# A change to a kernel

A Trainium2 kernel in raw Bass. Each change is traced through the code before it is run; then its result is given, and at the end why.

## The inputs

From the reference program:

~~~python
D_MODEL = 1024
BATCH = 1
SEQ = 1024
DEPTH = 1
DEC_BATCH = 1
DEC_SEQ = 64
PAST_LEN = 2048
CHUNK = 64
Q_BLOCK = 128
EPS = 1e-6
NEG_INF = -1e30
SSM_WIDTH = D_MODEL // 2
SSM_GROUP = 16
SSM_GROUPS = SSM_WIDTH // SSM_GROUP
SSM_STATE = 64
DT_MIN = 0.001
DT_MAX = 0.1
N_HEADS = 8
HEAD_DIM = 64
ATTN_WIDTH = N_HEADS * HEAD_DIM
IDX_HEADS = 8
IDX_DIM = 32
IDX_WEIGHT_SCALE = (IDX_HEADS * IDX_DIM) ** -0.5
TOPK_MAX = 256
N_GROUPS = 4
EXPERTS_PER_GROUP = 4
N_EXPERTS = N_GROUPS * EXPERTS_PER_GROUP
EXPERT_DIM = 256
TOP_K_IN_GROUP = 2
IN_SPLITS = (SSM_WIDTH, ATTN_WIDTH, HEAD_DIM, HEAD_DIM, IDX_HEADS * IDX_DIM, IDX_DIM, IDX_HEADS, D_MODEL, D_MODEL)
IN_WIDTH = sum(IN_SPLITS)
IN_OFFSETS = tuple(int(o) for o in np.cumsum(IN_SPLITS)[:-1])
kernel_name = 'chunk_causal_s5_dsa_hmoe_step'
~~~

The reference program's inputs, by name, type and shape:

~~~text
x_prompt: float32 [1, 1024, 1024]
x_sample: float32 [1, 64, 1024]
cache_k: float32 [1, 1, 2048, 64]
cache_v: float32 [1, 1, 2048, 64]
cache_kidx: float32 [1, 1, 2048, 32]
state_ssm_re: float32 [1, 1, 32, 64]
state_ssm_im: float32 [1, 1, 32, 64]
c_prompt: float32 [1, 1024]
c_sample: float32 [1, 1024]
w_ada: float32 [1, 1024, 6144]
b_ada: float32 [1, 6144]
w_in: float32 [1, 1024, 3496]
ssm_a_re: float32 [1, 32, 64]
ssm_a_im: float32 [1, 32, 64]
ssm_log_dt: float32 [1, 32]
ssm_b_re: float32 [1, 32, 64, 16]
ssm_b_im: float32 [1, 32, 64, 16]
ssm_c_re: float32 [1, 32, 16, 64]
ssm_c_im: float32 [1, 32, 16, 64]
ssm_d: float32 [1, 512]
w_glu: float32 [1, 512, 2048]
q_gain: float32 [1, 64]
k_gain: float32 [1, 64]
kidx_gain: float32 [1, 32]
w_attn_out: float32 [1, 512, 1024]
w_out: float32 [1, 1024, 1024]
w_route_group: float32 [1, 1024, 4]
b_route_group: float32 [1, 4]
w_route_expert: float32 [1, 1024, 16]
b_route_expert: float32 [1, 16]
w_gate: float32 [1, 16, 1024, 256]
w_up: float32 [1, 16, 1024, 256]
w_down: float32 [1, 16, 256, 1024]
~~~

## The kernel

This version passes the check below. Parts that the changes do not touch are left out, as marked.

~~~python
import math
from contextlib import ExitStack
import concourse.bass as bass
from concourse import mybir
F32 = mybir.dt.float32
BF16 = mybir.dt.bfloat16
I32 = mybir.dt.int32
U32 = mybir.dt.uint32
ALU = mybir.AluOpType
ACT = mybir.ActivationFunctionType
AX = mybir.AxisListType
P = 128
D = 1024
KD = D // P
SEQ, DEC = 1024, 64
NT = SEQ + DEC
# ... lines 17 to 20 left out
NS = PAST + DEC
# ... lines 22 to 26 left out
G, ST, J = 32, 64, 16
PAIR = G // 2
T = 8
NCH = SEQ // T
SCH = DEC // T
COLS = NCH + 1 + SCH + 1
# ... lines 33 to 41 left out
def rows_of(t):
    return P if t < PT else DEC
class Chain:
    def __init__(self, engine, sem):
        self.engine, self.sem, self.n = engine, sem, 0
# ... lines 47 to 52 left out
def constants(nc, m, A):
    made = m.sem("constants_made")
    with nc.Block() as block:
        @block.gpsimd
        def _(pool):
            step = Chain(pool, made)
            step(nc.gpsimd.memset(m.ident[:, :], 0.0))
            step(nc.gpsimd.affine_select(out=m.ident[:, :], in_=m.ident[:, :], compare_op=ALU.not_equal,
# ... lines 61 to 65 left out
def adaln_and_norm(nc, m, A):
    with ExitStack() as ctx:
        sb = lambda name, shape: ctx.enter_context(nc.sbuf_tensor(name, shape, F32))
# ... lines 69 to 82 left out
        c_in, c_t, c_s, ps, rowc, colt, colc = (m.sem("ad_" + k) for k in (
            "c_loaded", "c_transposed", "c_silu", "psum_ready", "rows_copied", "columns_transposed", "columns_copied"))
# ... lines 85 to 87 left out
        with nc.Block() as block:
# ... lines 89 to 109 left out
            def _(pe):
                pe.wait_ge(c_in, 48)
                nc.tensor.transpose(m.ps[:, 7, 0:2 * KD], c16[:, :], m.ident[0:2 * KD, 0:2 * KD]).then_inc(c_t, 1)
# ... lines 113 to 120 left out
                for j in range(2 * KD):
                    i = nc.tensor.transpose(m.ps[:, 6, 2 * j:2 * j + 2], row[0:2, j * P:(j + 1) * P], m.ident[0:2, 0:2])
                i.then_inc(colt, 1)
                for t in range(TILES):
# ... lines 125 to 131 left out
                    for k in range(KD):
                        i = nc.tensor.transpose(m.ps[:, 4 + 2 * (t % 2) + k // 4, (k % 4) * P:(k % 4) * P + r],
                                                x[0:r, t, k * P:(k + 1) * P], m.ident[0:r, 0:r])
# ... lines 135 to 187 left out
def project(nc, m, A, O):
    with ExitStack() as ctx:
        sb = lambda name, shape: ctx.enter_context(nc.sbuf_tensor(name, shape, F32))
# ... lines 191 to 203 left out
        nr, tr, ev, chain = (m.sem("pj_" + n) for n in ("normalised", "transposed", "evacuated", "dve_chain"))
        up, ue, red = (m.sem("pj_" + n) for n in ("u_psum", "u_copied", "reduced"))
# ... lines 206 to 208 left out
        with nc.Block() as block:
            @block.sync
            def _(sp):
# ... lines 212 to 227 left out
                sp.wait_ge(ue, TILES)
                sp.dma_start(m.us_dram, m.us[:, :]).then_inc(qst, 16)
# ... lines 230 to 235 left out
            def _(pe):
                def transposes(t):
# ... lines 238 to 241 left out
                    for j in range(8):
# ... lines 243 to 245 left out
                        i = nc.tensor.transpose(m.ps[:, 6 + j // 4, (j % 4) * P:(j % 4) * P + r], src, m.ident[0:r, 0:r])
                    i.then_inc(tr, 1)
                pe.wait_ge(gl, 48)
                nc.tensor.transpose(m.ps[0:HD, 7, 0:2], gqr[:, :], m.ident[0:2, 0:2]).then_inc(gqt, 1)
                pe.wait_ge(gqe, 1)
                pe.wait_ge(wl, 48)
                for t in range(TILES):
# ... lines 253 to 262 left out
                    if t >= 2:
                        pe.wait_ge(ue, t - 1)
                    for k in range(KD):
                        lhs = m.hT[:, k, t:SEQ:T] if t < T else m.hT[:, k, SEQ:NT]
                        i = nc.tensor.matmul(m.ps[0:r, 4 + t % 2, :], lhs, w[:, k, 0:512], start=k == 0, stop=k == KD - 1)
                    i.then_inc(up, 1)
# ... lines 269 to 272 left out
            def _(act):
# ... lines 274 to 276 left out
                for t in range(TILES):
# ... lines 278 to 294 left out
                    act.wait_ge(up, t + 1)
                    src = m.ps[0:r, 4 + t % 2, :]
                    if t < T:
                        i = nc.scalar.copy(m.u[:, :, t, :], src.rearrange("c (g j) -> c g j", j=J))
                    else:
                        i = nc.scalar.copy(m.us[:, :], src)
                    i.then_inc(ue, 1)
            @block.vector
            def _(dve):
                step = Chain(dve, chain)
# ... lines 305 to 316 left out
                for t in range(TILES):
# ... lines 318 to 325 left out
                    nc.vector.tensor_scalar(ms[:, 9:10], ss[:, 9:10], 1.0 / ID, EPS, ALU.mult, ALU.add).then_inc(msr, 1)
                    dve.wait_ge(rtr, t + 1)
                    step(nc.vector.reciprocal(rs, rt))
                    if t >= 2:
                        dve.wait_ge(tr, t - 1)
                        dve.wait_ge(kst[t % 2], 32 * (t // 2))
                    row = tok[0:r, t % 2, :]
                    nc.vector.tensor_tensor(qn[0:r, t % 2, :].rearrange("p (h d) -> p h d", d=HD),
                                            row[:, 0:512].rearrange("p (h d) -> p h d", d=HD),
                                            bc(rs[:, 0:8], 2, HD), ALU.mult)
                    nc.vector.scalar_tensor_tensor(kk[0:r, t % 2, :, :], bc(row[:, K0:K0 + HD], 1, 2), rs[:, 8:9],
                                                   bc(gk[0:r, :], 1, 2), ALU.mult, ALU.mult)
                    nc.vector.scalar_tensor_tensor(ki4[0:r, t % 2, :, :], bc(row[:, KI0:KI0 + ID], 1, 4), rs[:, 9:10],
                                                   bc(gki[0:r, :], 1, 4), ALU.mult, ALU.mult)
                    nc.vector.tensor_scalar(m.wi[0:r, t, :], row[:, WI0:WI0 + IH], (IH * ID) ** -0.5, None, ALU.mult)
                    vd = m.v[:, t, :] if t < PT else m.vs[0:DEC, CB, :]
                    nc.vector.tensor_copy(vd, row[:, V0:V0 + HD]).then_inc(nr, 1)
                    if t:
                        evacuate(t - 1)
                evacuate(PT)
def cache_keys(nc, m, A):
    with ExitStack() as ctx:
        sb = lambda name, shape: ctx.enter_context(nc.sbuf_tensor(name, shape, F32))
        ck = sb("ck_k", [P, CB, HD])
        cki = sb("ck_ki", [P, CB, ID])
        kk = sb("ck_kk", [P, CB, 2, HD])
        ki4 = sb("ck_ki4", [P, CB, 4, ID])
        zs = sb("ck_z", [DEC, 512])
        ld, dup, tr, ev, zl, zp, ze = (m.sem("ck_" + n) for n in (
            "loaded", "repeated", "transposed", "evacuated", "z_loaded", "z_transposed", "z_copied"))
# ... lines 356 to 365 stand in the diff
                nc.vector.tensor_copy(m.kTs[:, PAST:], m.kT[:, SEQ:NT])
                nc.vector.tensor_copy(m.kiTs[:, PAST:], m.kiT[:, SEQ:NT])
                nc.vector.tensor_copy(kk[:, :, :, :], bc(ck[:, :, :], 2, 2))
                nc.vector.tensor_copy(ki4[:, :, :, :], bc(cki[:, :, :], 2, 4)).then_inc(dup, 1)
                for g in range(2 * CB // 4):
                    dve.wait_ge(tr, g + 1)
                    dst = (m.kTs, m.kiTs)[g // 4][:, (g % 4) * 512:(g % 4 + 1) * 512]
                    nc.vector.tensor_copy(dst, m.ps[:, g % 4, :]).then_inc(ev, 1)
            @block.scalar
            def _(act):
                act.wait_ge(zp, 1)
# ... lines 377 to 386 stand in the diff
                        pe.wait_ge(ev, g - 3)
                    for j in range(4):
                        b = (g % 4) * 4 + j
# ... lines 390 to 395 stand in the diff
ROUND = 1.5 * 2.0 ** 23
PI_BELOW = 3.1415925
class ComplexSteps:
    def __init__(self, nc, step):
        self.nc, self.step = nc, step
    def mul(self, out_re, out_im, a_re, a_im, b_re, b_im, tmp, negate_im=False):
        v, step = self.nc.vector, self.step
        step(v.tensor_tensor(tmp, a_re, b_re, ALU.mult))
        step(v.tensor_tensor(out_re, a_im, b_im, ALU.mult))
        step(v.tensor_tensor(out_re, tmp, out_re, ALU.subtract))
        step(v.tensor_tensor(tmp, a_re, b_im, ALU.mult))
        step(v.tensor_tensor(out_im, a_im, b_re, ALU.mult))
        step(v.tensor_tensor(out_im, tmp, out_im, ALU.add))
        if negate_im:
            step(v.tensor_scalar(out_im, out_im, -1.0, None, ALU.mult))
def ssm_parameters(nc, m, A):
    AC = 256
    ada = range(2 * D // AC, 6 * D // AC)
    wada = A.w_ada.rearrange("(k p) n -> p k n", p=P)
    with ExitStack() as ctx:
        sb = lambda name, shape: ctx.enter_context(nc.sbuf_tensor(name, shape, F32))
        rows = sb("sp_rows", [PAIR, 5, P])
        ldt = sb("sp_logdt", [PAIR, 2])
        prm = sb("sp_prm", [P, 5, PAIR])
        cin = sb("sp_c", [P, 2, 2, P])
        cT = sb("sp_cT", [P, 2, PAIR, J])
        b = sb("sp_b", [P, 2, PAIR, J])
        bb = sb("sp_bb", [P, 2, PAIR, J])
        s = sb("sp_small", [P, 24, PAIR])
        pw = sb("sp_powers", [P, 2, PAIR, T + 1])
# ... lines 426 to 432 stand in the diff
        a1, a2, a3, th, trig = m.sem("sp_dt"), m.sem("sp_decays"), m.sem("sp_adt"), m.sem("sp_angles"), m.sem("sp_trig")
        aw = sb("sp_ada_w", [P, 2, KD, AC])
        ab = sb("sp_ada_b", [1, 2, AC])
        arow = idle[0:2, G * P:G * P + AC]
# ... lines 437 to 444 stand in the diff
        def load_c(engine, j):
            a = (A.ssm_c_re, A.ssm_c_im)[j]
            for q in range(PAIR):
                dst = cin[J * (q % 8):J * (q % 8 + 1), j, q // 8, :].rearrange("j (g p) -> j g p", g=2)
                engine.dma_start(dst, a[2 * q:2 * q + 2].rearrange("g j p -> j g p")).then_inc(lc if j == 0 else lc1, 16)
        def load_mod_weights(engine, i):
            j = ada[i]
            engine.dma_start(aw[:, i % 2, :, :], wada[:, :, j * AC:(j + 1) * AC]).then_inc(awl[i % 2], 16)
            engine.dma_start(ab[:, i % 2, :], A.b_ada[:, j * AC:(j + 1) * AC]).then_inc(awl[i % 2], 16)
        with nc.Block() as block:
            @block.sync
            def _(sp):
                for j, a in enumerate((A.ssm_a_re, A.ssm_a_im)):
                    sp.dma_start(rows[:, j, :], a.rearrange("(q g) p -> q (g p)", g=2)).then_inc(ld, 16)
                for j, a in enumerate((A.state_ssm_re, A.state_ssm_im)):
                    sp.dma_start(rows[:, 2 + j, :], a[0].rearrange("(q g) p -> q (g p)", g=2)).then_inc(ld, 16)
                sp.dma_start(ldt[:, :], A.ssm_log_dt.rearrange("(q g) -> q g", g=2)).then_inc(ld, 16)
                for j, a in enumerate((A.ssm_b_re, A.ssm_b_im)):
                    sp.dma_start(b[:, j, :, :], a.rearrange("(q g) p j -> (g p) q j", g=2)).then_inc(lc, 16)
                load_c(sp, 0)
                sp.dma_start(dd[:, :, :].rearrange("j g i -> j (g i)"),
                             A.ssm_d.rearrange("(o n) -> o n", o=1).broadcast_to([J, 512])).then_inc(lc, 16)
# ... lines 467 to 477 stand in the diff
                nc.gpsimd.memset(m.M[:, :, :], 0.0).then_inc(mz, 1)
            @block.tensor
            def _(pe):
                def mod_chunks(some):
                    for i in some:
                        pe.wait_ge(awl[i % 2], 32 * (i // 2 + 1))
                        if i >= 2:
                            pe.wait_ge(aev, i - 1)
                        for k in range(KD):
                            nc.tensor.matmul(m.ps[0:2, 6 + i % 2, 0:AC], m.cT[:, k, :], aw[:, i % 2, k, :],
                                             start=k == 0, stop=False)
                        nc.tensor.matmul(m.ps[0:2, 6 + i % 2, 0:AC], m.ones[0:1, 0:2], ab[0:1, i % 2, :],
                                         start=False, stop=True).then_inc(aps, 1)
                def input_matrices(some):
                    for x in some:
                        if x == 1:
                            pe.wait_ge(cte, 1)
                        if x >= 6:
                            pe.wait_ge(wev, x - 5)
                        for y in range(4):
                            n = 4 * x + y
                            i = nc.tensor.transpose(m.ps[:, x % 6, P * y:P * (y + 1)],
                                                    wt[:, n // PAIR, n % PAIR, :, :].rearrange("p t j -> p (t j)"), m.ident[:, :])
                        i.then_inc(wps, 1)
                mod_chunks(range(0, 1))
                pe.wait_ge(ldp, 1)
                for j in range(5):
                    i = nc.tensor.transpose(m.ps[:, 0, PAIR * j:PAIR * (j + 1)], rows[:, j, :], m.ident[0:PAIR, 0:PAIR])
                i.then_inc(tr, 1)
                mod_chunks(range(1, 4))
                pe.wait_ge(lc, 16 * (3 + PAIR))
                pe.wait_ge(lc1, 16 * PAIR)
                for j in range(4):
                    i = nc.tensor.transpose(m.ps[:, 1, P * j:P * (j + 1)], cin[:, j // 2, j % 2, :], m.ident[:, :])
                i.then_inc(tr, 1)
                mod_chunks(range(4, 8))
                pe.wait_ge(wtr, 1)
                input_matrices(range(0, 6))
                mod_chunks(range(8, 12))
                pe.wait_ge(bbr, 1)
                input_matrices(range(6, 8))
                pe.wait_ge(wev, 8)
                for x in range(4):
                    if x == 3:
                        pe.wait_ge(kcp, 2)
                    for g in range(8 * x, 8 * x + 8):
                        h = slice(ST * (g % 2), ST * (g % 2 + 1))
                        y = (g % 8) // 2
                        for c in range(2):
                            i = nc.tensor.matmul(m.ps[0:J, (2 * x + g % 2) % 6, P * y:P * (y + 1)], bb[h, c, g // 2, :],
                                                 m.V[h, c, g // 2, 0:T, :].rearrange("p t i -> p (t i)"),
                                                 start=c == 0, stop=c == 1)
                    i.then_inc(kps, 1)
# ... lines 531 to 533 left out
            def _(act):
# ... lines 535 to 540 left out
                nc.scalar.activation(m.r8[:, :], adt, ACT.Exp, scale=float(T)).then_inc(a2, 1)
# ... lines 542 to 555 left out
            def _(dve):
                step = Chain(dve, chain)
# ... lines 558 to 567 left out
                step(v.tensor_scalar(ang8, ang, float(T), None, ALU.mult))
# ... lines 569 to 606 left out
                tv = tmp[:, 0:PAIR * J].rearrange("p (q j) -> p q j", j=J)
                cx.mul(bb[:, 0, :, :], bb[:, 1, :, :], bc(cr, 2, J), bc(ci, 2, J), b[:, 0, :, :], b[:, 1, :, :], tv)
                for q4 in range(4):
                    q = slice(4 * q4, 4 * q4 + 4)
                    tv = tmp[:, 0:4 * T * J].rearrange("p (q t j) -> p q t j", q=4, t=T)
                    rev = pw[:, :, q, T - 1::-1]
                    cx.mul(wt[:, 0, q], wt[:, 1, q], bc(rev[:, 0], 3, J), bc(rev[:, 1], 3, J),
                           bc(bb[:, 0, q, :], 2, T), bc(bb[:, 1, q, :], 2, T), tv)
                v.tensor_copy(s[:, 21, 0:1], wt[:, 0, 0, 0, 0:1]).then_inc(wtr, 1)
# ... lines 616 to 618 left out
                for q4 in range(4):
                    q = slice(4 * q4, 4 * q4 + 4)
                    tv = tmp[:, 0:4 * (T + 1) * J].rearrange("p (q t j) -> p q t j", q=4, t=T + 1)
                    cx.mul(m.V[:, 0, q], m.V[:, 1, q], bc(pr[:, q, :], 3, J), bc(pi[:, q, :], 3, J),
                           bc(cT[:, 0, q, :], 2, T + 1), bc(cT[:, 1, q, :], 2, T + 1), tv, negate_im=True)
                v.tensor_copy(s[:, 22, 0:1], wt[:, 0, 0, 0, 0:1]).then_inc(bbr, 1)
                for x in range(8):
                    dve.wait_ge(wps, x + 1)
                    v.tensor_copy(m.W[:, x // 4, 4 * (x % 4):4 * (x % 4) + 4, :].rearrange("p q n -> p (q n)"),
                                  m.ps[:, x % 6, :]).then_inc(wev, 1)
                tc, ts = m.rot[:, 0, :, :], m.rot[:, 1, :, :]
                v.memset(tc[:, :, 0], 1.0)
                v.memset(ts[:, :, 0], 0.0)
                step(v.tensor_copy(tc[:, :, 1], cs8))
                step(v.tensor_copy(ts[:, :, 1], sn8))
                n = 1
                while n < NCH:
                    tv = tmp[:, 0:PAIR * n].rearrange("p (q n) -> p q n", n=n)
                    cx.mul(tc[:, :, n + 1:2 * n + 1], ts[:, :, n + 1:2 * n + 1], tc[:, :, 1:n + 1], ts[:, :, 1:n + 1],
                           tc[:, :, n:n + 1].broadcast_to([P, PAIR, n]), ts[:, :, n:n + 1].broadcast_to([P, PAIR, n]), tv)
                    n *= 2
                v.tensor_copy(m.rot[:, :, :, S0:COLS], m.rot[:, :, :, 0:COLS - S0])
                step(v.tensor_copy(m.decay[:, :, :], bc(m.r8[:, :], 2, COLS)))
                v.memset(m.decay[:, :, 0], 0.0)
                v.memset(m.decay[:, :, S0], 0.0)
                v.tensor_copy(m.h0[:, :, :], prm[:, 2:4, :])
                i = v.tensor_tensor(dd[:, :, :], dd[:, :, :], bc(m.ident[0:J, 0:J], 1, G), ALU.mult)
                step(i)
                for x in range(8):
                    dve.wait_ge(kps, x // 2 + 1)
                    g0 = 8 * (x // 2) + x % 2
                    v.tensor_copy(ksb[:, g0:min(g0 + 8, G):2, :],
                                  m.ps[0:J, x % 6, :].rearrange("j (g n) -> j g n", n=P)).then_inc(kcp, 1)
                dve.wait_ge(kcp, 8)
                v.tensor_tensor(ksb[:, :, 0:J], ksb[:, :, 0:J], dd[:, :, :], ALU.add).then_inc(kev, 1)
def ssm_scan(nc, m, A, O):
    GQ, PQ = G // 4, PAIR // 4
    with ExitStack() as ctx:
        sb = lambda name, shape: ctx.enter_context(nc.sbuf_tensor(name, shape, F32))
        us = sb("sc_us", [SCH, GQ, T, J])
        uT = sb("sc_uT", [P, 2, GQ, COLS])
# ... lines 660 to 675 stand in the diff
                engine.wait_ge(up, q)
            for g in range(half * GQ // 2, (half + 1) * GQ // 2):
                c = q * P + g * J
                engine.dma_start(us[:, g, :, :], m.us_dram.rearrange("(c s) n -> c s n", s=T)[:, :, c:c + J]).then_inc(usl[half], 16)
        with nc.Block() as block:
            @block.sync
            def _(sp):
                def store_z(q):
                    sp.wait_ge(zte, q + 1)
                    dst = m.z_dram.rearrange("(c t) n -> c t n", t=T)
                    for g in range(GQ):
# ... lines 687 to 694 stand in the diff
                    store_z(q)
# ... lines 696 to 704 stand in the diff
                    load_us(nc.gpsimd, 1, q)
            @block.tensor
            def _(pe):
                def inputs(q):
                    if q:
                        pe.wait_ge(zc, q)
                    for g in range(GQ):
                        src = m.u[:, GQ * q + g, :, :].rearrange("c t j -> c (t j)")
                        nc.tensor.transpose(m.ps[:, g // 4, (g % 4) * P:(g % 4 + 1) * P], src, m.ident[:, :])
                    for half in range(2):
                        pe.wait_ge(usl[half], 16 * GQ // 2 * (q + 1))
                    for g in range(GQ):
                        i = nc.tensor.transpose(m.ps[:, 2, g * SCH:(g + 1) * SCH], us[:, g, :, :].rearrange("c t j -> c (t j)"),
                                                m.ident[0:SCH, 0:SCH])
                    i.then_inc(up, 1)
                    pe.wait_ge(ue, q + 1)
                    for c in range(2):
                        for n in range(PQ):
                            x = PQ * c + n
                            for g in range(2):
                                i = nc.tensor.matmul(
                                    m.ps[ST * g:ST * (g + 1), x // 3, (x % 3) * COLS:(x % 3 + 1) * COLS],
                                    m.W[:, c, PQ * q + n, ST * g:ST * (g + 1)], uT[:, q % 2, 2 * n + g, :], start=True, stop=True)
# ... lines 728 to 734 stand in the diff
                        out = m.ps[:, 3 + g % 2, (g // 2) * P:(g // 2 + 1) * P]
                        nc.tensor.matmul(out, uT[:, q % 2, g, 1:1 + NCH], m.M[:, GQ * q + g, :], start=True, stop=False)
                        for c in range(2):
                            nc.tensor.matmul(out, hh[h, q % 2, c, g // 2, 0:NCH],
                                             m.V[h, c, PQ * q + g // 2, 1:T + 1, :].rearrange("p t i -> p (t i)"),
                                             start=False, stop=c == 1)
                    for g in range(GQ):
                        h = slice(ST * (g % 2), ST * (g % 2 + 1))
                        out = m.ps[:, 5 + g % 2, (g // 2) * SCH:(g // 2 + 1) * SCH]
                        nc.tensor.matmul(out, m.M[:, GQ * q + g, :], uT[:, q % 2, g, S0 + 1:COLS], start=True, stop=False)
                        for c in range(2):
                            i = nc.tensor.matmul(out, m.V[h, c, PQ * q + g // 2, 1:T + 1, :].rearrange("p t i -> p (t i)"),
                                                 hh[h, q % 2, c, g // 2, S0:S0 + SCH], start=False, stop=c == 1)
                    i.then_inc(yp, 1)
                    pe.wait_ge(ye, q + 1)
                    for t in range(T):
                        nc.tensor.transpose(m.ps[:, 3 + t // 4, (t % 4) * P:(t % 4 + 1) * P], y[q][:, t, :], m.ident[:, :])
                    i = nc.tensor.transpose(m.ps[0:GQ * SCH, 5, 0:P], yso[:, :, :].rearrange("p x n -> p (x n)"), m.ident[:, :])
                    i.then_inc(ypt, 1)
                pe.wait_ge(zero, 1)
                inputs(0)
                inputs(1)
                for q in range(4):
                    outputs(q)
                    if q + 2 < 4:
                        inputs(q + 2)
                pe.wait_ge(fin, 1)
                for j in range(4):
                    i = nc.tensor.transpose(m.ps[0:PAIR, 7, j * P:(j + 1) * P], last[:, j, :], m.ident[:, :])
                i.then_inc(fp, 1)
            @block.scalar
            def _(act):
                def inputs(q):
                    act.wait_ge(up, q + 1)
                    for x in range(2):
                        nc.scalar.copy(uT[:, q % 2, 4 * x:4 * x + 4, 1:NCH + 1], m.ps[:, x, :].rearrange("p (g c) -> p g c", g=4))
                    nc.scalar.copy(uT[:, q % 2, :, S0 + 1:COLS],
                                   m.ps[:, 2, 0:GQ * SCH].rearrange("p (g c) -> p g c", g=GQ)).then_inc(ue, 1)
                act.wait_ge(zero, 1)
                inputs(0)
                inputs(1)
                for q in range(4):
                    act.wait_ge(yp, q + 1)
                    for x in range(2):
                        nc.scalar.activation(y[q].rearrange("c t (g i) -> c t g i", i=J)[:, :, x:GQ:2, :],
                                             m.ps[:, 3 + x, :].rearrange("c (g t i) -> c t g i", g=4, t=T), ACT.Gelu_apprx_tanh)
                    nc.scalar.activation(yso[:, :, :], m.ps[:, 5:7, 0:GQ * SCH // 2], ACT.Gelu_apprx_tanh).then_inc(ye, 1)
                    act.wait_ge(ypt, q + 1)
                    for x in range(2):
                        nc.scalar.copy(m.zT[:, q, 0:SEQ].rearrange("p (c t) -> p t c", t=T)[:, 4 * x:4 * x + 4, :],
                                       m.ps[:, 3 + x, :].rearrange("p (t c) -> p t c", t=4))
                    if q >= 2:
                        act.wait_ge(zst[q % 2], 16 * GQ)
                    nc.scalar.copy(yst[:, q % 2, :], m.ps[0:GQ * SCH, 5, 0:P]).then_inc(zte, 1)
# ... lines 789 to 791 left out
            def _(dve):
                step = Chain(dve, chain)
# ... lines 794 to 797 left out
                i.then_inc(zero, 1)
                for q in range(4):
                    dve.wait_ge(zp, q + 1)
# ... lines 801 to 818 left out
                    if q >= 2:
                        dve.wait_ge(yp, q - 1)
# ... lines 821 to 828 left out
                    v.tensor_copy(last[:, 2:4, qs], hh[:, q % 2, :, :, COLS - 1]).then_inc(hr, 1)
                dve.wait_ge(hr, 4)
                v.tensor_copy(last[:, :, 0:1], last[:, :, 0:1]).then_inc(fin, 1)
                dve.wait_ge(fp, 1)
                v.tensor_copy(lastT[:, :, :].rearrange("q a n -> q (a n)"), m.ps[0:PAIR, 7, :]).then_inc(fe, 1)
# ... lines 834 to 836 left out
SC_W = SC_SAMPLE + PAST + DEC
MK_COL = {t: P * sum(j + 1 for j in range(t)) for t in range(PT)}
MK_SAMPLE = P * sum(j + 1 for j in range(PT))
MK_W = MK_SAMPLE + PAST + DEC
def keys_of(t):
    return (P * (t + 1), MK_COL[t]) if t < PT else (PAST + DEC, MK_SAMPLE)
def pieces(n, size=1024):
    return [(k, min(size, n - k)) for k in range(0, n, size)]
def index_scores(nc, m):
    tiles = [PT] + list(SEL)
    units = [(i, t, k, w) for i, t in enumerate(tiles) for k, w in pieces(PAST + DEC if t == PT else P * (t + 1))]
    steps = [(i, t, k, w, h) for i, t, k, w in units for h in range(IH // 2 if t == PT else IH)]
    with ExitStack() as ctx:
        sb = lambda name, shape: ctx.enter_context(nc.sbuf_tensor(name, shape, F32))
# ... lines 851 to 854 left out
        other = sb("ix_other_half", [DEC, PAST + DEC])
        ps, rl, acc, qr, zero, wsl, ol = (m.sem("ix_" + n) for n in (
            "psum", "relu", "added", "queries_ready", "zeroed", "w_sample_loaded", "other_loaded"))
        before = [next(n for n, s in enumerate(steps) if s[0] == i) for i in range(len(tiles))]
        with nc.Block() as block:
            @block.sync
            def _(sp):
                for x in range(2):
                    sp.dma_start(ws[DEC * x:DEC * (x + 1), :], m.wi[0:DEC, PT, IH // 2 * x:IH // 2 * (x + 1)]).then_inc(wsl, 16)
                sp.wait_ge(acc, before[1])
                sp.dma_start(other[:, :], m.sc[DEC:P, SC_SAMPLE:SC_SAMPLE + PAST + DEC]).then_inc(ol, 16)
            @block.gpsimd
            def _(pool):
                nc.gpsimd.memset(qs[:, :, :], 0.0)
                nc.gpsimd.memset(qz[:, :, :, :], 0.0).then_inc(zero, 1)
                pool.wait_ge(zero, 1)
# ... lines 871 to 900 left out
            def _(dve):
                dve.wait_ge(wsl, 32)
                for n, (_, t, k0, w, h) in enumerate(steps):
# ... lines 904 to 913 left out
                    if t < PT and h == IH - 1:
                        nc.vector.memset(m.sc[0:DEC, c + w - DEC:c + w], NEG)
                dve.wait_ge(ol, 16)
                total = m.sc[0:DEC, SC_SAMPLE:SC_SAMPLE + PAST + DEC]
                nc.vector.tensor_tensor(total, total, other[:, :], ALU.add)
SPANS = ((0, 512), (512, 512), (1024, DEC))
def select_keys_and_gates(nc, m, A):
# ... lines 921 to 927 left out
    lists = [(P, SC_COL[t], P * (t + 1), MK_COL[t]) for t in SEL] + [(DEC, SC_SAMPLE, PAST + DEC, MK_SAMPLE)]
    with ExitStack() as ctx:
        sb = lambda name, shape, dt=F32: ctx.enter_context(nc.sbuf_tensor(name, shape, dt))
# ... lines 931 to 937 left out
        hits = sb("tk_hits", [P, PAST + DEC], BF16)
        eq = sb("tk_eq", [P, PAST + DEC])
        pre = sb("tk_pre", [P, PAST + DEC])
# ... lines 941 to 946 left out
        chain, loop, done, dup = m.sem("tk_chain"), m.sem("tk_loop"), m.sem("tk_mask_ready"), m.sem("tk_mask_copied")
        wl, st = ([m.sem(f"gt_{n}{i}") for i in range(2)] for n in ("w_loaded", "stored"))
        ql = m.sem("gt_q_loaded")
        ps, ev, pc = m.sem("gt_psum"), m.sem("gt_from_psum"), m.sem("gt_pool_chain")
        with nc.Block() as block:
            @block.sync
            def _(sp):
# ... lines 954 to 968 left out
                sp.dma_start(m.mask[DEC:P, MK_SAMPLE:MK_W], m.mask[0:DEC, MK_SAMPLE:MK_W]).then_inc(dup, 16)
# ... lines 970 to 1008 left out
            def _(dve):
                step = Chain(dve, chain)
# ... lines 1011 to 1048 left out
                for t in range(2):
                    c = MK_COL[t] + P * (t + 1)
                    i = v.memset(m.mask[0:DEC, c - DEC:c], NEG)
# ... lines 1052 to 1055 left out
def attention(nc, m, A):
# ... lines 1057 to 1066 left out
    with ExitStack() as ctx:
        sb = lambda name, shape, dt=F32: ctx.enter_context(nc.sbuf_tensor(name, shape, dt))
        qb = sb("at_qb", [P, 4, P])
        s = sb("at_s", [P, 3, PAST + DEC])
# ... lines 1071 to 1078 left out
        qz, sp_, sd, mxr, nbr, er, tp, te, pv, oc, rr, otp, ote, osr, osm = (m.sem("at_" + n) for n in (
            "qb_ready", "s_psum", "s_masked", "max_ready", "bias_ready", "exp_ready", "p_transposed", "p_copied",
            "pv_psum", "o_copied", "recip_ready", "o_transposed", "oT_copied", "os_ready", "os_moved"))
        with nc.Block() as block:
            @block.tensor
            def _(pe):
                def scores(u):
                    _, t, h = units[u]
                    for c, (k0, w) in enumerate(chunks[u]):
# ... lines 1088 to 1098 left out
                        i.then_inc(sp_, 1)
                def transposes(u):
                    pe.wait_ge(er, u + 1)
                    for g, bs in enumerate(groups[u]):
# ... lines 1103 to 1105 left out
                        for j, (k, x) in enumerate(bs):
                            i = nc.tensor.transpose(m.ps[0:x, 4 + n % 2, j * P:(j + 1) * P], s[:, u % 3, k:k + x], m.ident[:, :])
# ... lines 1108 to 1118 left out
                def output(p):
# ... lines 1120 to 1125 left out
                    for j in range(4):
                        i = nc.tensor.transpose(m.ps[:, 7, j * P:j * P + r], o[0:r, p % 2, j * P:(j + 1) * P], m.ident[0:r, 0:r])
# ... lines 1128 to 1143 left out
            def _(dve):
# ... lines 1145 to 1162 left out
                for x in range(2):
                    half = slice(HD * x, HD * (x + 1))
                    v.tensor_copy(qb[half, :, DEC * x:DEC * (x + 1)], m.attnT[half, :, SEQ:NT]).then_inc(qz, 1)
                v.memset(sm[:, :], 0.0).then_inc(qz, 1)
                for u, (p, t, h) in enumerate(units):
# ... lines 1168 to 1170 left out
                    for c, (k0, w) in enumerate(chunks[u]):
                        n = c_at[u] + c
                        dve.wait_ge(sp_, n + 1)
# ... lines 1174 to 1211 left out
            def _(sp):
# ... lines 1213 to 1218 left out
                dst = o[0:DEC, 0, :].rearrange("p (j x d) -> p j x d", j=4, x=2)
                for x in range(2):
                    sp.dma_start(dst[:, :, x, :], os_[DEC * x:DEC * (x + 1), :, :]).then_inc(osm, 16)
# ... lines 1222 to 1228 left out
        sb = lambda name, shape: ctx.enter_context(nc.sbuf_tensor(name, shape, F32))
# ... lines 1230 to 1233 left out
        ps, dv, mbl = m.sem("mg_psum"), m.sem("mg_dve_chain"), m.sem("mg_mod_loaded")
# ... lines 1235 to 1270 left out
def output_projection(nc, m, A):
    with ExitStack() as ctx:
        sb = lambda name, shape: ctx.enter_context(nc.sbuf_tensor(name, shape, F32))
# ... lines 1274 to 1282 left out
        pm, dm, pa, sqr, msr, rtr, rcp, hm, hr, tp, te, rp, re, one = (m.sem("op_" + n) for n in (
# ... lines 1284 to 1289 left out
        with nc.Block() as block:
            @block.sync
            def _(sp):
                sp.dma_start(wr[:, :, 0:NG], A.w_route_group.rearrange("(k p) n -> p k n", p=P)).then_inc(wl, 16)
                sp.dma_start(wr[:, :, NG:], A.w_route_expert.rearrange("(k p) n -> p k n", p=P)).then_inc(wl, 16)
                for t in range(TILES + 1):
# ... lines 1296 to 1301 left out
                    if t:
# ... lines 1303 to 1306 left out
                        sp.wait_ge(hr, u + 1)
# ... lines 1308 to 1314 left out
            def _(pe):
# ... lines 1316 to 1324 left out
                def transposes(t):
                    r = rows_of(t)
                    pe.wait_ge(hr, t + 1)
                    if t:
                        pe.wait_ge(te, t)
                    for k in range(KD):
                        i = nc.tensor.transpose(m.ps[:, 4 + k // 4, (k % 4) * P:(k % 4) * P + r],
                                                h2[0:r, t % 2, k * P:(k + 1) * P], m.ident[0:r, 0:r])
# ... lines 1333 to 1351 left out
            def _(pool):
                for t in range(TILES):
# ... lines 1354 to 1358 left out
                    nc.gpsimd.tensor_tensor(h2[0:r, t % 2, :], h2[0:r, t % 2, :], sh2[0:r, int(t == PT), :],
                                            ALU.add).then_inc(hr, 1)
# ... lines 1361 to 1410 left out
def routing(nc, m, A):
    LT = MAXT + 3
    with ExitStack() as ctx:
        sb = lambda name, shape, dt=F32: ctx.enter_context(nc.sbuf_tensor(name, shape, dt))
# ... lines 1415 to 1418 left out
        base = sb("rt_base", [P, TILES + 1, NE])
# ... lines 1420 to 1430 left out
        bl, io, chain, ex1, ex2, ea, mr, pp, zs, sr, sct, rl, rf, rp = (m.sem("rt_" + n) for n in (
# ... lines 1432 to 1436 left out
        with nc.Block() as block:
            @block.sync
            def _(sp):
# ... lines 1440 to 1442 left out
                sp.dma_start(m.tok_dram.rearrange("(a p) o -> a (p o)", p=P), spare[:, :]).then_inc(zs, 16)
# ... lines 1444 to 1446 left out
            def _(pool):
# ... lines 1448 to 1451 left out
                pool.wait_ge(zs, 16)
# ... lines 1453 to 1466 left out
            def _(pe):
# ... lines 1468 to 1472 left out
                nc.tensor.transpose(m.ps[:, 2, 0:MAXT * 2], rowsf[:, :], m.ident[0:MAXT * 2, 0:MAXT * 2]).then_inc(rp, 1)
            @block.vector
            def _(dve):
                v = nc.vector
                step = Chain(dve, chain)
# ... lines 1478 to 1504 left out
                for c, oh in enumerate((oh1, oh2)):
                    step(tt(s16[:, c], bc(ohg, 3, EPG), bc(oh, 2, NG), ALU.mult))
                    step(v.memset(s16[DEC:P, c, PT, :, :], 0.0))
# ... lines 1508 to 1552 left out
def experts(nc, m, A):
    PAIRS = (-(-2 * NT // SLOTS) + 1) // 2, MAXT // 2
    with ExitStack() as ctx:
        sb = lambda name, shape, dt=F32: ctx.enter_context(nc.sbuf_tensor(name, shape, dt))
# ... lines 1557 to 1568 left out
        ic, rc, tp, xed, xea, gp, slr, hr, dn, yea, yed = (m.sem("ex_" + n) for n in (
            "index_copied", "row_copied", "x_transposed", "xT_by_dve", "xT_by_act", "gate_up_psum", "silu_ready", "hid_ready",
            "down_psum", "y_by_act", "y_by_dve"))
        idle = sb("ex_idle", [1, 7])
# ... lines 1573 to 1576 left out
        def wait_alone(place, sem, value):
            nc.gpsimd.wait_ge(sem, value)
            nc.gpsimd.tensor_tensor(idle[:, place:place + 1], idle[:, 0:1], idle[:, 0:1], ALU.add)
        def run(engine, body, before=None, after=None):
# ... lines 1581 to 1594 left out
        with nc.Block() as block:
# ... lines 1596 to 1611 left out
            def _(pool):
# ... lines 1613 to 1642 left out
                nc.gpsimd.memset(idle[:, 0:1], 0.0).then_inc(idle_set, 1)
# ... lines 1644 to 1646 left out
            def _(pe):
                def transposes(i, b, f):
# ... lines 1649 to 1651 left out
                    for q in (2 * f, 2 * f + 1):
                        wait(pe, (xed, xea)[q % 2], 2 * n + q // 2)
                        for k in range(2):
                            for a in range(2):
                                j = nc.tensor.transpose(m.ps[:, q % 2, SLOTS * k + P * a:SLOTS * k + P * (a + 1)],
                                                        xg[:, b, a, P * (2 * q + k):P * (2 * q + k + 1)], m.ident[:, :])
                        j.then_inc(tp, 1)
                def gate_up(i, b, f):
# ... lines 1660 to 1664 left out
                    wait(pe, hr, 2 * n - 1 + f)
# ... lines 1666 to 1671 left out
                def down(i, b):
                    n = 2 * i + b
                    pe.wait_ge(wdl[b], 16 * i + 16)
                    pe.wait_ge(hr, 2 * n + 2)
# ... lines 1676 to 1691 left out
            def _(act):
# ... lines 1693 to 1695 left out
                def silu(i, b, f):
                    n = 2 * i + b
                    act.wait_ge(gp, 2 * n + f + 1)
                    wait(act, hr, 2 * n - 1 + f)
# ... lines 1700 to 1716 left out
            def _(dve):
# ... lines 1718 to 1721 left out
                def hidden(i, b, f):
                    dve.wait_ge(slr, 2 * (2 * i + b) + f + 1)
                    v.tensor_tensor(hid[:, b, f, :], sl[:, f, :], m.ps[:, 2 + f, SLOTS:2 * SLOTS], ALU.mult).then_inc(hr, 1)
# ... lines 1725 to 1740 left out
def combine(nc, m, A, O):
    with ExitStack() as ctx:
        sb = lambda name, shape: ctx.enter_context(nc.sbuf_tensor(name, shape, F32))
# ... lines 1744 to 1748 left out
        chain, orr = m.sem("cb_dve_chain"), m.sem("cb_out_ready")
        with nc.Block() as block:
            @block.vector
            def _(dve):
                step = Chain(dve, chain)
# ... lines 1754 to 1781 left out
                    sp.wait_ge(os_[i], 16 * ((TILES - i + NB - 1) // NB))
def fresh_semaphores(nc, m):
    nc.clear_and_free_semaphores(m.sems)
    nc.all_engine_barrier()
    m.sems = []
def new_semaphore(nc, m, name):
    m.sems.append(nc.alloc_semaphore(name))
    return m.sems[-1]
def program(nc, A, O, stop=99):
    ctx = ExitStack()
    m = Mem()
    m.sems = []
    m.sem = lambda name: new_semaphore(nc, m, name)
    with ctx:
        def sb(name, shape, dt=F32):
            return ctx.enter_context(nc.sbuf_tensor(name, shape, dt))
        m.ps = ctx.enter_context(nc.psum_tensor("ps", [P, 8, 512], F32))
        m.ident = sb("ident", [P, P])
        m.ones = sb("ones", [P, P])
        m.tri = sb("tri", [P, P])
        m.cT = sb("cT", [P, KD, 2])
        m.mod_dram = nc.dram_tensor("mod", [2, 6 * D], F32, kind="Internal").ap()
        m.hT = sb("hT", [P, KD, NT])
        constants(nc, m, A)
        m.pj_loaded = m.sem("pj_weights_loaded")
        m.q_dram = nc.dram_tensor("q_dram", [P, 4, NT], F32, kind="Internal").ap()
        m.qiT = sb("qiT", [P, 2, NT])
        m.kT = sb("kT", [P, NT])
        m.kiT = sb("kiT", [P, NT])
        m.v = sb("v", [P, PT, HD])
        m.vs = sb("vs", [P, CB + 1, HD])
# ... lines 1813 to 1818 stand in the diff
        m.tok_dram = nc.dram_tensor("tok_dram", [MAXT * SLOTS, 1], I32, kind="Internal").ap()
        m.gb_dram = nc.dram_tensor("gate_b_dram", [P, KD, NT], F32, kind="Internal").ap()
        m.left_dram = nc.dram_tensor("merge_left_dram", [P, KD, NT], F32, kind="Internal").ap()
        m.z_dram = nc.dram_tensor("z_dram", [DEC, 512], F32, kind="Internal").ap()
        m.us_dram = nc.dram_tensor("us_dram", [DEC, 512], F32, kind="Internal").ap()
        with nc.sbuf_tensor("u", [P, G, T, J], F32) as m.u, nc.sbuf_tensor("us", [DEC, 512], F32) as m.us:
            with nc.sbuf_tensor("qT", [P, 4, NT], F32) as m.qT, nc.sbuf_tensor("pj_w", [P, KD, 1024 + RW], F32) as m.pj_w:
                adaln_and_norm(nc, m, A)
                if stop <= 1: return
                project(nc, m, A, O)
            if stop <= 2: return
            with ExitStack() as ssm:
                ssb = lambda name, shape: ssm.enter_context(nc.sbuf_tensor(name, shape, F32))
                m.M = ssb("M", [P, G, P])
                m.V = ssb("V", [P, 2, PAIR, T + 1, J])
                m.W = ssb("W", [P, 2, PAIR, P])
                m.rot = ssb("rot", [P, 2, PAIR, COLS])
                m.decay = ssb("decay", [P, PAIR, COLS])
                m.r8 = ssb("r8", [P, PAIR])
# ... lines 1838 to 1844 stand in the diff
            asb = lambda name, shape, dt=F32: at.enter_context(nc.sbuf_tensor(name, shape, dt))
            m.mask = asb("mask", [P, MK_W], BF16)
            m.kTs = asb("kTs", [P, PAST + DEC])
# ... lines 1848 to 1853 stand in the diff
            flat = lambda a: a[:, :, :].rearrange("p k n -> p (k n)")
            m.wout = flat(m.hT)[:, 0:KD * D].rearrange("p (k n) -> p k n", k=KD)
            m.modA = flat(m.zT)[:, 0:4 * D].rearrange("p (a s n) -> p a s n", a=2, s=2)
            attention(nc, m, A)
        fresh_semaphores(nc, m)
        if stop <= 5: return
        m.logits = sb("logits", [P, TILES, NG + NE])
        m.gate2 = flat(m.attnT)[:, 0:2 * D].rearrange("p (a s n) -> p a s n", a=1, s=2)
        with nc.sbuf_tensor("mergedT", [P, KD, NT], F32) as m.mergedT, nc.sbuf_tensor("shift2", [P, 1, 2, D], F32) as m.shift2:
            merge(nc, m, A)
            if stop <= 6: return
            output_projection(nc, m, A)
        if stop <= 7: return
        m.wt = sb("choice_weight", [P, 2, TILES])
        m.slot = sb("slot", [P, 2, TILES], I32)
        m.slot_row = sb("slot_row", [P, MAXT * 2], I32)
        m.slot_token = sb("slot_token", [P, MAXT * 2 + 4], I32)
        m.tile_expert = sb("tile_expert", [P, MAXT + 3], I32)
        m.pairs = sb("pairs", [P, 2], I32)
        routing(nc, m, A)
        if stop <= 8: return
        experts(nc, m, A)
        combine(nc, m, A, O)
_INS = ['x_prompt', 'x_sample', 'cache_k', 'cache_v', 'cache_kidx', 'state_ssm_re', 'state_ssm_im',
        'c_prompt', 'c_sample', 'w_ada', 'b_ada', 'w_in', 'ssm_a_re', 'ssm_a_im', 'ssm_log_dt',
        'ssm_b_re', 'ssm_b_im', 'ssm_c_re', 'ssm_c_im', 'ssm_d', 'w_glu', 'q_gain', 'k_gain', 'kidx_gain',
        'w_attn_out', 'w_out', 'w_route_group', 'b_route_group', 'w_route_expert', 'b_route_expert',
        'w_gate', 'w_up', 'w_down']
_LAYERED = {n for n in _INS if n.startswith(('w_', 'cache', 'state', 'ssm'))}
_OUTS = [('y_prompt', (1, SEQ, D)), ('y_sample', (1, DEC, D)),
         ('k_prompt', (1, 1, SEQ, HD)), ('v_prompt', (1, 1, SEQ, HD)), ('kidx_prompt', (1, 1, SEQ, ID)),
         ('ssm_re_prompt', (1, 1, G, ST)), ('ssm_im_prompt', (1, 1, G, ST)),
         ('k_sample', (1, 1, DEC, HD)), ('v_sample', (1, 1, DEC, HD)), ('kidx_sample', (1, 1, DEC, ID)),
         ('ssm_re_sample', (1, 1, G, ST)), ('ssm_im_sample', (1, 1, G, ST))]
# ... lines 1888 to 1906 left out
~~~

## The check

Each version is built for the chip and then run in the instruction-level simulator with its race detector on. The run must end, and the outputs must be finite and agree with the reference within bounds. A version can fail by a data race, a semaphore race, a deadlock, NaN or inf, wrong values, a read of memory that it has not written, or a refusal by the build. The simulator fills memory that was never written with NaN and refuses most reads of bytes that still belong to an earlier tile.

## Change 1, to the kernel above

~~~diff
--- before.py
+++ after.py
@@ -356,10 +356,13 @@
         with nc.Block() as block:
             @block.sync
             def _(sp):
-                sp.dma_start(zs[:, :], m.z_dram).then_inc(zl, 16)
                 sp.dma_start(ck[:, :, :], A.cache_k[0].rearrange("(b p) d -> p b d", p=P)).then_inc(ld, 16)
                 sp.dma_start(cki[:, :, :], A.cache_kidx[0].rearrange("(b p) d -> p b d", p=P)).then_inc(ld, 16)
                 sp.dma_start(m.vs[:, 0:CB, :], A.cache_v[0].rearrange("(b p) d -> p b d", p=P)).then_inc(ld, 16)
+                for i in range(2):
+                    sp.wait_ge(m.zst[i], 16 * 2 * (G // 4))
+                sp.dma_start(zs[:, :], m.z_dram).then_inc(zl, 16)
+                sp.wait_ge(m.fst, 64)
             @block.vector
             def _(dve):
                 dve.wait_ge(ld, 48)
@@ -377,10 +380,6 @@
                 nc.scalar.copy(m.zT[:, :, SEQ:NT], m.ps[:, 4, 0:4 * DEC].rearrange("p (q n) -> p q n", q=4)).then_inc(ze, 1)
             @block.tensor
             def _(pe):
-                pe.wait_ge(zl, 16)
-                for q in range(4):
-                    i = nc.tensor.transpose(m.ps[:, 4, q * DEC:(q + 1) * DEC], zs[:, q * P:(q + 1) * P], m.ident[0:DEC, 0:DEC])
-                i.then_inc(zp, 1)
                 pe.wait_ge(dup, 1)
                 for g in range(2 * CB // 4):
                     if g >= 4:
@@ -390,6 +389,10 @@
                         src = (kk, ki4)[g // 4][:, b, :, :].rearrange("p a d -> p (a d)")
                         i = nc.tensor.transpose(m.ps[:, g % 4, j * P:(j + 1) * P], src, m.ident[:, :])
                     i.then_inc(tr, 1)
+                pe.wait_ge(zl, 16)
+                for q in range(4):
+                    i = nc.tensor.transpose(m.ps[:, 4, q * DEC:(q + 1) * DEC], zs[:, q * P:(q + 1) * P], m.ident[0:DEC, 0:DEC])
+                i.then_inc(zp, 1)
 TWO_PI_HI = 6.28125
 TWO_PI_MID = 0.0019350051879882812
 TWO_PI_LO = 2 * math.pi - TWO_PI_HI - TWO_PI_MID
@@ -426,7 +429,7 @@
         idle = m.zT[:, :, :].rearrange("p a n -> p (a n)")
         wt = idle[:, 0:2 * PAIR * P].rearrange("p (c q t j) -> p c q t j", c=2, q=PAIR, t=T)
         tmp = sb("sp_tmp", [P, PAIR * NCH // 2])
-        ksb = idle[0:J, 0:G * P].rearrange("j (g n) -> j g n", g=G)
+        ksb = m.kernel_rows = idle[0:J, 0:G * P].rearrange("j (g n) -> j g n", g=G)
         dd = m.tokqi[0:J, :, :].rearrange("j a n -> j (a n)").rearrange("j (g i) -> j g i", g=G)
         ld, lc = m.sem("sp_loaded"), m.sem("sp_c_loaded")
         ldp, chain, tr, trd = m.sem("sp_dt_rows"), m.sem("sp_dve_chain"), m.sem("sp_transposed"), m.sem("sp_copied")
@@ -437,8 +440,8 @@
         awl = [m.sem(f"sp_ada_w_loaded{i}") for i in range(2)]
         kcp, cte, lc1 = m.sem("sp_k_copied"), m.sem("sp_cT_copied"), m.sem("sp_c_im_loaded")
         ast, aps, aev = m.sem("sp_ada_stored"), m.sem("sp_ada_psum"), m.sem("sp_ada_copied")
-        wtr, wps, wev, kps, kev, mz, mst, bbr = (m.sem("sp_" + n) for n in (
-            "wt_ready", "w_psum", "w_copied", "k_psum", "k_ready", "m_zeroed", "m_stored", "bb_ready"))
+        wtr, wps, wev, kps, kev, mz, bbr = (m.sem("sp_" + n) for n in (
+            "wt_ready", "w_psum", "w_copied", "k_psum", "k_ready", "m_zeroed", "bb_ready"))
         (dt, adt, ang, ang8, dec, n1, r1, sn, cs, n8, rr8, sn8, cs8, num, den, rden, t1, cr, ci, ab1, ab8) = \
             (s[:, j, :] for j in range(21))
         ar, ai, h0r, h0i, ldtT = (prm[:, j, :] for j in range(5))
@@ -467,11 +470,6 @@
                 for i in range(2, len(ada)):
                     sp.wait_ge(aps, i - 1)
                     load_mod_weights(sp, i)
-                sp.wait_ge(mz, 1)
-                sp.wait_ge(kev, 1)
-                for p in range(T):
-                    sp.dma_start(m.M[J * p:J * (p + 1), :, J * p:P], ksb[:, :, 0:P - J * p]).then_inc(mst, 16)
-                sp.wait_ge(mst, 16 * T)
             @block.gpsimd
             def _(pool):
                 load_c(nc.gpsimd, 1)
@@ -660,16 +658,17 @@
         z = sb("sc_z", [P, 4, PQ, COLS])
         hh = sb("sc_h", [P, 2, 2, PQ, COLS])
         yso = sb("sc_ys", [P, 2, GQ * SCH // 2])
-        yst = sb("sc_ys_rows", [GQ * SCH, 2, P])
         y = [m.u[:, GQ * q:GQ * (q + 1), :, :].rearrange("c g t i -> c (g t i)").rearrange("c (t n) -> c t n", t=T)
              for q in range(4)]
         h1 = sb("sc_seen", [P, 1])
         last = sb("sc_last", [P, 4, PAIR])
         lastT = m.tokqi[0:PAIR, :, :].rearrange("q a n -> q (a n)").rearrange("q (a n) -> q a n", a=4)
-        usl, zst = ([m.sem(f"sc_{n}{i}") for i in range(2)] for n in ("us_loaded", "z_stored"))
-        up, ue, zp, chain, hr, yp, ye, ypt, zte, fin, fp, fe, fst, zero = (m.sem("sc_" + n) for n in (
+        usl, m.zst = ([m.sem(f"sc_{n}{i}") for i in range(2)] for n in ("us_loaded", "z_stored"))
+        m.fst, mst = m.sem("sc_last_stored"), m.sem("sc_m_stored")
+        zst, fst, yst = m.zst, m.fst, m.z_rows
+        up, ue, zp, chain, hr, yp, ye, ypt, zte, fin, fp, fe, zero = (m.sem("sc_" + n) for n in (
             "u_transposed", "u_copied", "z_psum", "dve_chain", "h_ready", "y_psum", "y_gelu", "y_transposed",
-            "zT_copied", "last_ready", "last_transposed", "last_copied", "last_stored", "zeroed"))
+            "zT_copied", "last_ready", "last_transposed", "last_copied", "zeroed"))
         zc = m.sem("sc_z_copied")
         def load_us(engine, half, q):
             if q:
@@ -687,8 +686,11 @@
                         at = (GQ // 2 * (g % 2) + g // 2) * SCH
                         sp.dma_start(dst[:, :, q * P + g * J:q * P + (g + 1) * J],
                                      yst[at:at + SCH, q % 2, :].rearrange("c (t i) -> c t i", i=J)).then_inc(zst[q % 2], 16)
-                for q in range(3):
-                    load_us(sp, 0, q)
+                load_us(sp, 0, 0)
+                for p in range(T):
+                    sp.dma_start(m.M[J * p:J * (p + 1), :, J * p:P], m.kernel_rows[:, :, 0:P - J * p]).then_inc(mst, 16)
+                load_us(sp, 0, 1)
+                load_us(sp, 0, 2)
                 store_z(0)
                 load_us(sp, 0, 3)
                 for q in range(1, 4):
@@ -696,9 +698,6 @@
                 sp.wait_ge(fe, 1)
                 for j, o in enumerate((O.ssm_re_prompt, O.ssm_im_prompt, O.ssm_re_sample, O.ssm_im_sample)):
                     sp.dma_start(o[0, 0].rearrange("(q g) p -> q (g p)", g=2), lastT[:, j, :]).then_inc(fst, 16)
-                sp.wait_ge(fst, 64)
-                for i in range(2):
-                    sp.wait_ge(zst[i], 32 * GQ)
             @block.gpsimd
             def _(pool):
                 for q in range(4):
@@ -728,7 +727,9 @@
                     i.then_inc(zp, 1)
                 def outputs(q):
                     pe.wait_ge(hr, q + 1)
-                    if q:
+                    if q == 0:
+                        pe.wait_ge(mst, 16 * T)
+                    else:
                         pe.wait_ge(zte, q)
                     for g in range(GQ):
                         h = slice(ST * (g % 2), ST * (g % 2 + 1))
@@ -1813,6 +1814,7 @@
         m.wi = sb("wi", [P, TILES, IH])
         m.tokqi = sb("tokqi", [P, 2, IH * ID])
         m.zT = sb("zT", [P, 4, NT])
+        m.z_rows = sb("z_rows", [G // 4 * SCH, 2, P])
         m.x1_dram = nc.dram_tensor("x1_dram", [NT, D], F32, kind="Internal").ap()
         m.h2_dram = nc.dram_tensor("h2_dram", [NT, D], F32, kind="Internal").ap()
         m.y_dram = nc.dram_tensor("y_dram", [2 * NT + MAXT * SLOTS, D], F32, kind="Internal").ap()
@@ -1838,7 +1840,6 @@
                 m.h0 = ssb("h0", [P, 2, PAIR])
                 ssm_parameters(nc, m, A)
                 ssm_scan(nc, m, A, O)
-        fresh_semaphores(nc, m)
         if stop <= 3: return
         m.attnT = sb("attnT", [P, 4, NT])
         with ExitStack() as at:
@@ -1848,6 +1849,7 @@
             with nc.sbuf_tensor("sc", [P, SC_W], F32) as m.sc:
                 with nc.sbuf_tensor("kiTs", [P, PAST + DEC], F32) as m.kiTs:
                     cache_keys(nc, m, A)
+                    fresh_semaphores(nc, m)
                     index_scores(nc, m)
                 select_keys_and_gates(nc, m, A)
                 if stop == 4: return
~~~

### Trace

1. Hunks in order.
 - `cache_keys` sync: the `zs` load moves behind the cache loads, with waits on `m.zst[0..1]` and later `m.fst`.
 - `cache_keys` tensor: the four z transposes (bank 4, `zl`, `zp`) move behind the key groups (banks 0 to 3).
 - `ssm_parameters`: `ksb` also becomes `m.kernel_rows`, a view of `m.zT`. `mst` is dropped, as are eight DMAs into `m.M` and the waits on `mz`, `kev` and `mst`.
 - `ssm_scan`: `yst` becomes `m.z_rows`; `m.zst`, `m.fst` and `mst` are defined there; the `m.M` DMAs go between `load_us(sp, 0, 0)` and `load_us(sp, 0, 1)`; final waits go; `outputs(0)` waits on `mst`.
 - `program`: `m.z_rows` is allocated next to `m.zT`, and `fresh_semaphores` moves behind `cache_keys`.

2. Is the moved `m.M` fill ordered? Its former guards were `sp.wait_ge(mz, 1)` and `sp.wait_ge(kev, 1)`. The fill now sits in the next Block. The existing kernel hands `kiTs`, whose last copies DVE makes in `cache_keys`, to the next function: PE there waits at most `ev` 4 of 8. So the Block boundary already carries finished compute writes from one engine to another. The memset of `m.M` and the last add into `ksb` cross the same boundary. Eight DMAs add 8*16 = 128 = `16 * T`, and PE waits for 128 before its first read of `m.M`.

3. Does anything overwrite `m.kernel_rows` before those DMAs have read it? It covers partitions 0 to 15, columns 0 to 4095 of flattened `zT`. The first printed scan write to `zT` is ACT's copy for q = 0 after `act.wait_ge(ypt, q + 1)`. `ypt` is 1 only after PE passed `mst` 128. The scan's list of buffers shows no other alias of `zT`. Closed by `pe.wait_ge(mst, 16 * T)`.

4. Does the SP queue deadlock? `load_us(sp, 0, 0)` has no wait on `up`, the M DMAs have none, and `load_us(sp, 0, 1)` waits `up` 1, which PE gives in `inputs(0)`. `load_us(sp, 0, 2)` waits `up` 2, given by `inputs(1)`, which stands before `outputs(0)`. No cycle.

5. Are the late stores guarded? G is 32, GQ is 8. Each `store_z(q)` gives 8*16 = 128 to `zst[q % 2]`; q = 0, 2 give 256 to one and q = 1, 3 give 256 to the other. `16 * 2 * (G // 4)` is 256, so `zs` loads `z_dram` after every store. The Trainium skill says that a DMA reading what an earlier DMA wrote must wait for its completion semaphore (DMA: Bandwidth & Descriptors), and this wait does so. `m.fst` gets four times 16 = 64, also waited for. The pending reads come from `m.z_rows` and `m.tokqi`, both of which outlive the scan, so reuse of scan space by `ck` or `kk` does not touch them.

6. Do the moved transposes hang or collide? DVE needs `ld` 48, supplied by the first three DMAs. PE runs g = 0, g = 4 (`ev` 1) and g = 7 (`ev` 4) without needing `zl`. Then `zl` 16 comes from SP, whose waits depend only on scan stores. ACT waits for `zp` and reads bank 4, while DVE reads banks 0 to 3. No cycle and no shared bank.

7. Is the later clear safe? `ld`, `zl`, `zst` and `fst` reach their totals under waits in `cache_keys`, and the two users of `m.zst` outside the scan precede the clear. Seven `ck_` semaphores join the earlier generation. Its full count has left-out lines, but the printed names stay below the 256 on the core, of which some are reserved.

8. Space: `yst` was `[GQ * SCH, 2, P]`, 2*128*4 = 1024 bytes per partition, alive only in the scan. The new `z_rows` has the same 1024 bytes, but lives through every later function, `ssm_parameters` included. Fewer partitions still reserve the bytes on all 128. What does that phase hold? Persistent buffers, in bytes:
 - `ident`, `ones`, `tri`: 1536; `cT`: 64; `hT` 8*1088*4 = 34816; `qiT` 8704; `kT` 4352; `kiT` 4352. Sum 53824.
 - `v` 2048; `vs` 17*64*4 = 4352; `wi` 9*8*4 = 288; `tokqi` 2048; `zT` 17408. Sum 79968.
 - `u` 32*8*16*4 = 16384; `us` 2048. Sum 98400.

9. The SSM buffers, with COLS = 128 + 1 + 8 + 1 = 138: `M` 16384; `V` 2*16*9*16*4 = 18432; `W` 16384; `rot` 2*16*138*4 = 17664; `decay` 8832; `r8` 64; `h0` 128. Sum 77888, running total 176288. `qT` and `pj_w` have been released by then.

10. Locals of `ssm_parameters`: `rows` 2560; `ldt` 8; `prm` 320; `cin`, `cT`, `b`, `bb` 2048 each, 8192; `s` 1536; `pw` 2*16*9*4 = 1152; `tmp` 16*64*4 = 4096; `aw` 2*8*256*4 = 16384; `ab` 2048. Sum 36296. `wt`, `ksb` and `arow` are views of `zT`, and `dd` is a view of `tokqi`, so they add nothing.

11. Before the change: 98400 + 77888 + 36296 = 212584. The Trainium skill's SBUF page gives 224 KiB active less 16 KiB of descriptor scratch, about 208 KiB, which is 212992 bytes. The old version fits with 408 bytes left, which agrees with its having passed. With `z_rows` the total is 213608, 616 bytes over. Rounding up of allocations could only increase it. Could the scan's saving help? No: the scan locals `us` 4096, `uT`, `z` and `hh` 8832 each and a few small ones stay near 31 KiB, and the saving falls in that phase, not where `aw` and `tmp` are alive. Nothing in the diff shrinks a buffer of `ssm_parameters`; moving `mst` frees no SBUF.

12. Weighing: the synchronisation of the moved DMAs, transposes and clear closes on every printed line. The lifetime of `m.z_rows` does not: it adds 1 KiB to a phase with 408 bytes free. Allocation is settled at build, ahead of any run. The forecast is a refusal for lack of SBUF space in `ssm_parameters`, around the last locals `aw` and `ab`. The remaining doubt is the exact byte limit, given as approximate.

Verdict before the run: the build refuses it (chance of passing: 9 in 100).

### Result

The version was refused by the build.

~~~text
AssertionError: ran out of SBUF while allocating tensor sp_ada_b (dt.float32[1, 2, 256]); need 2048B, have 1248B (base=228096, top=229344)
  line 1906, in kernel: program(nc, ins, outs, STOP)
  line 1841, in program: ssm_parameters(nc, m, A)
  line 438, in ssm_parameters: ab = sb("sp_ada_b", [1, 2, AC])
  line 419, in <lambda>: sb = lambda name, shape: ctx.enter_context(nc.sbuf_tensor(name, shape, F32))
~~~

## Trying a fix

Steps 8 to 12 found this fault: `z_rows`, allocated beside `m.zT`, lives through `ssm_parameters`. The message gives `sp_ada_b` a need of 2048 bytes and 1248 left, 800 short; without the 1024 bytes of `z_rows`, 2272 would remain. The rows need existing storage.

~~~diff
--- before.py
+++ after.py
@@ -666,5 +666,6 @@
         usl, m.zst = ([m.sem(f"sc_{n}{i}") for i in range(2)] for n in ("us_loaded", "z_stored"))
         m.fst, mst = m.sem("sc_last_stored"), m.sem("sc_m_stored")
-        zst, fst, yst = m.zst, m.fst, m.z_rows
+        zst, fst = m.zst, m.fst
+        yst = m.us[:, 0:2 * P].rearrange("p (b n) -> p b n", b=2)
         up, ue, zp, chain, hr, yp, ye, ypt, zte, fin, fp, fe, zero = (m.sem("sc_" + n) for n in (
             "u_transposed", "u_copied", "z_psum", "dve_chain", "h_ready", "y_psum", "y_gelu", "y_transposed",
@@ -1815,5 +1816,4 @@
         m.tokqi = sb("tokqi", [P, 2, IH * ID])
         m.zT = sb("zT", [P, 4, NT])
-        m.z_rows = sb("z_rows", [G // 4 * SCH, 2, P])
         m.x1_dram = nc.dram_tensor("x1_dram", [NT, D], F32, kind="Internal").ap()
         m.h2_dram = nc.dram_tensor("h2_dram", [NT, D], F32, kind="Internal").ap()
~~~

`sp_ada_b` regains 1024 bytes and fits with 224 left. `m.us` has the 64 rows, and the scan reads `us_dram` instead. Its scope ends before `cache_keys`, but the later `attnT` and `mask` over those bytes are not written there, and `cache_keys` waits for all stores. The risk is a left-out use of `m.us` after `project`, or a check on its ended scope; both look unlikely. Chance of passing: 83 in 100.

The patched version passed the check.

The run confirms that the build now fits and that the check accepts `m.us` as store rows past its scope; it was not run on a chip. The patch cures the fault and gives up only the separate buffer `z_rows`; the late stores and the moved fill stay. Left-out uses of `m.us` were guessed at; the moved hunks were not tested singly.

## Why change 1 failed

The deciding rule comes from the message (every tensor must lie below top) and from the code's nested lifetimes: a buffer costs its bytes in every phase that its scope spans. Before the change `yst` was a local of `ssm_scan`, allocated only after the locals of `ssm_parameters` had been released, so the two never counted together. The patched version puts the rows into bytes already reserved in both phases.

On a chip. The build refuses this version, so no program exists and nothing reaches a chip.

The trace in hindsight. The forecast was right. Steps 8 to 11 decided it: a phase-by-phase sum, with `z_rows` alive while `ab` is allocated.

False in step 11: "fits with 408 bytes left"; the message implies 224. False too: "616 bytes over"; the shortfall is 800. Step 12 repeats "408 bytes free". The printed shapes do sum to 211560 before `ab`. Top is 32 bytes below 224 KiB, and the other 152 bytes are not explained by the listed sizes; likely padding or reserved space.

Step 7 rested on left-out semaphore counts. The refusal itself did not test the synchronisation in steps 2 to 7; the patched version keeps it, with `m.us` in place of `z_rows`, and passed the check as a whole.

To carry over. When a buffer is moved to an outer scope, add its bytes to every phase it now spans, above all the fullest, and count the allocator's overhead when the margin is a few hundred bytes.
